# A change to a kernel

A Trainium2 kernel in raw Bass. Each change is traced through the code before it is run; then its result is given, and at the end why.

## The inputs

From the reference program:

~~~python
D_MODEL = 1024
BATCH = 1
SEQ = 512
DEPTH = 1
DEC_BATCH = 8
DEC_SEQ = 1
PAST_LEN = 4096
PAGE_SIZE = 128
D_A = D_MODEL
H_A = 8
DK_A = D_A // H_A
DV_A = D_A // H_A
D_B = D_MODEL
P_B = 64
H_B = D_B // P_B
N_STATE = 128
G_B = 2
CONV_W = 4
D_CONV_A = 2 * D_A
D_CONV_B = D_B + 2 * G_B * N_STATE
D_MIX = D_A + D_B
SPLIT_SIZES = (D_A, D_A, D_A, D_A, H_A, H_A, D_B, D_CONV_B, H_B)
D_PROJ = sum(SPLIT_SIZES)
CHUNK = 128
PEER_HEADS = 8
N_KEYS = 128
N_EXPERTS = N_KEYS * N_KEYS
D_KEY = 256
PEER_TOPK = 16
PEER_BLOCK = 256
EPS = 1e-6
kernel_name = 'hymba_mlstm_ssd_peer_step'
~~~

The reference program's inputs, by name, type and shape:

~~~text
x_prompt: float32 [1, 512, 1024]
x_sample: float32 [8, 1, 1024]
c_prompt: float32 [1, 1024]
c_sample: float32 [8, 1024]
state_mlstm_c: float32 [1, 8, 8, 128, 128]
state_mlstm_n: float32 [1, 8, 8, 128]
state_mlstm_m: float32 [1, 8, 8]
state_mlstm_conv: float32 [1, 8, 3, 2048]
state_ssm: float32 [1, 8, 16, 64, 128]
state_ssm_conv: float32 [1, 8, 3, 1536]
w_ada: float32 [1, 1024, 6144]
b_ada: float32 [1, 6144]
norm1_g: float32 [1, 1024]
norm2_g: float32 [1, 1024]
w_in: float32 [1, 1024, 6688]
mlstm_gate_b: float32 [1, 2, 8]
conv_a_w: float32 [1, 4, 2048]
conv_a_b: float32 [1, 2048]
mlstm_norm_g: float32 [1, 1024]
conv_b_w: float32 [1, 4, 1536]
conv_b_b: float32 [1, 1536]
dt_bias: float32 [1, 16]
a_log: float32 [1, 16]
d_skip: float32 [1, 16]
ssm_norm_g: float32 [1, 1024]
w_out: float32 [1, 2048, 1024]
peer_w_query: float32 [1, 1024, 2048]
peer_sub_keys: float32 [1, 2, 128, 128]
peer_u: float32 [1, 16384, 1024]
peer_v: float32 [1, 16384, 1024]
final_norm_g: float32 [1024]
~~~

## The kernel

This version passes the check below. Parts that the changes do not touch are left out, as marked.

~~~python
from contextlib import ExitStack
import concourse.bass as bass
from concourse import mybir
F32 = mybir.dt.float32
F32R = mybir.dt.float32r
BF16 = mybir.dt.bfloat16
U32 = mybir.dt.uint32
ALU = mybir.AluOpType
ACT = mybir.ActivationFunctionType
AX_X = mybir.AxisListType.X
P = 128
D = 1024
KD = D // P
T = 512
B = 8
N = T + B
HN = N // 2
L = 128
NC = T // L
H_A = 8
# ... lines 21 to 24 left out
NQ, NK, NV, NO, NZ, NX = 0, 8, 16, 24, 32, 40
# ... lines 26 to 39 left out
        self.engine, self.sem, self.n = engine, sem, 0
# ... lines 41 to 49 left out
    def sem(self, name):
        self.semaphores.append(self.nc.alloc_semaphore(name=name))
        return self.semaphores[-1]
# ... lines 53 to 56 left out
class Area:
    def __init__(self, nc, ctx, name, size):
        self.nc, self.name, self.views = nc, name, 0
        self.offset = -(-nc.sbuf_base // 32) * 32
        ctx.enter_context(nc.sbuf_tensor(name, [P, size], F32))
def carve(area, at, shape, dt=F32):
# ... lines 63 to 69 left out
class Modulation:
    GROUPS = 4
    def __init__(self, nc, S, cols):
        self.nc, self.S, self.cols = nc, S, cols
    def multiply(self, row_bank, w):
        per = KD // self.GROUPS
# ... lines 76 to 85 left out
        at = slice(first, first + n)
# ... lines 87 to 92 left out
        sem = ctx.sem
        self.nc, self.A, self.S, self.XH, self.XL, self.x_dram = nc, A, S, XH, XL, x_dram
# ... lines 95 to 100 left out
        self.hT = S.proj[:, SLOTS - KD:SLOTS, :]
        self.sums = pairs[1]
        self.ps = [banks[2], banks[3], pairs[0][:, 0, :], banks[0], banks[1], pairs[0][:, 1, :], pairs[1][:, 0, :], pairs[1][:, 1, :]]
# ... lines 104 to 136 left out
        A = self.A
        for tile, at, src in self.loads:
# ... lines 139 to 141 left out
        wv = A["w_ada"][0].rearrange("(k p) n -> p k n", p=P)
# ... lines 143 to 145 left out
        A, S = self.A, self.S
# ... lines 147 to 150 left out
        for at, col, n in ((0, IG0, 8), (32, IG0 + 8, 8), (64, DT0, 16)):
            sp.dma_start(S.wg[:, :, at:at + n], wi[:, :, col:col + n]).then_inc(self.small_in, 16)
        for row, src in enumerate((A["mlstm_gate_b"][0, 0], A["mlstm_gate_b"][0, 1])):
# ... lines 154 to 158 left out
        nc, S = self.nc, self.S
        own = Chain(pool, self.pool_own)
# ... lines 161 to 166 left out
        own(nc.gpsimd.affine_select(out=S.far[:, :], in_=S.far[:, :], compare_op=ALU.is_ge, fill=FAR,
                                    base=0, pattern=[[1, P]], channel_multiplier=-1))
    def vector(self, dve, own):
        nc, S, ps, V = self.nc, self.S, self.ps, self.nc.vector
# ... lines 171 to 219 left out
        nc, S, A = self.nc, self.S, self.nc.scalar.activation
# ... lines 221 to 227 left out
        own = Chain(act, self.act_own)
# ... lines 229 to 237 left out
        S, A = self.S, self.nc.scalar.activation
# ... lines 239 to 251 left out
        nc, S, ps = self.nc, self.S, self.ps
# ... lines 253 to 292 left out
        sem = ctx.sem
        self.nc, self.S, self.R, self.O, self.at = nc, S, R, O, 0
# ... lines 295 to 298 left out
        R.a, R.M = row(H_A), row(H_A)
        R.cum, R.dt = row(H_B), row(H_B)
# ... lines 301 to 314 left out
        self.acted, self.zeroed, self.rowed, self.columned, self.expanded, self.spread, self.act_own, self.pool_own, self.out_done = (
            sem(n + "_gate") for n in ("acted", "zeroed", "rowed", "columned", "expanded", "spread", "act_own", "pool_own", "out_done"))
# ... lines 317 to 321 left out
        own = Chain(pool, self.pool_own)
        own(self.nc.gpsimd.memset(self.pick, 0.0))
        for at in (0, 32):
# ... lines 325 to 328 left out
        nc, S, R = self.nc, self.S, self.R
# ... lines 330 to 341 left out
        nc, S, R = self.nc, self.S, self.R
        A = nc.scalar.activation
# ... lines 344 to 365 left out
        S, R, v = self.S, self.R, self.nc.vector
# ... lines 367 to 438 left out
        sem = ctx.sem
        self.nc, self.S, self.R, self.O, self.z_in = nc, S, R, O, z_in
# ... lines 441 to 451 left out
        self.X = [view((P, NC, L)) for _ in range(2)]
        self.E = [view((P, NC, L)) for _ in range(2)]
        self.so = view((P, 2, P))
        self.a, self.cb, self.py, self.px = banks
        self.m = {n: sem(n + "_ssd") for n in ("bc_in", "bc_out", "x_in", "x_out", "spread", "xs", "exps", "weighed", "y_in", "y_out", "inter_in", "state", "inter_out",
                                                "t_in", "t_out", "so_in", "so_ready", "o_done")}
        self.tok = lambda slot, c: S.proj[:, slot, c * L:(c + 1) * L]
    def tensor(self, pe, s, k):
        nc, S, m, HG = self.nc, self.S, self.m, self.HG
        tok, g = self.tok, s // 2
# ... lines 462 to 534 left out
        S, m, V, HG = self.S, self.m, self.nc.vector, self.HG
# ... lines 536 to 567 left out
        S, m = self.S, self.m
# ... lines 569 to 591 left out
        S, m, V, HG = self.S, self.m, self.nc.vector, self.HG
# ... lines 593 to 609 left out
def front_phase(nc, A, S, R, O, XH, XL, x_dram):
    per = 2
    cols = per * P
    wv = A["w_in"][0].rearrange("(k p) n -> p k n", p=P)
# ... lines 614 to 625 left out
    before = lambda n, act: sum(1 for i in range(n) if on_act[i] == act)
# ... lines 627 to 631 left out
    with Phase(nc) as ctx:
        sb = lambda n, s, d=F32: ctx.enter_context(nc.sbuf_tensor(f"{n}_in", s, d))
        wb = [sb(f"wb{i}", [P, KD, cols]) for i in range(2)]
        wH = [sb(f"wH{i}", [P, KD, P], F32R) for i in range(2)]
        wL = [sb(f"wL{i}", [P, KD, P], F32R) for i in range(2)]
        y = sb("y", [P, 2, T])
        ps = [ctx.enter_context(nc.psum_tensor(f"ps{i}_in", [P, 2, 512], F32)) for i in range(2)]
        banks = [ctx.enter_context(nc.psum_tensor(f"bank{i}_in", [P, 512], F32)) for i in range(4)]
        w_in = [ctx.sem(f"w_in{i}_in") for i in range(2)]
        high, low, product, by_act, by_dve, own_s, convd, used = (ctx.sem(f"{n}_in") for n in ("high", "low", "product", "by_act", "by_dve", "dve_own", "convd", "used"))
        X = Ssd(nc, S, R, O, ctx, 0, banks, by_act)
# ... lines 643 to 671 left out
        def _(act):
            own = Chain(act, G.act_own)
            def move_high(n):
                if n % per == 0:
                    act.wait_ge(w_in[n // per % 2], 16 * (n // (2 * per) + 1))
                if n >= 2:
                    act.wait_ge(product, n - 1)
                nc.scalar.activation(wH[n % 2][:, :, :], wb[n // per % 2][:, :, n % per * P:(n % per + 1) * P], ACT.Identity).then_inc(high, 1)
# ... lines 680 to 740 left out
        def _(pe):
            B0.tensor(pe)
            pe.wait_ge(low, 1)
            for k in range(KD):
                pe.wait_ge(B0.x_low, k + 1)
                for h in range(2):
                    tok = slice(h * HN, (h + 1) * HN)
# ... lines 748 to 754 left out
            for n in range(1, len(chunks)):
# ... lines 756 to 758 left out
                for h in range(2):
                    tok = slice(h * HN, (h + 1) * HN)
# ... lines 761 to 777 left out
        def _(dve):
            V = nc.vector
            own = Chain(dve, own_s)
            def conv(n, slot, raw, taps, stride, bias):
# ... lines 782 to 791 left out
                for j in (2, 1, 0):
                    d = 3 - j
                    last = V.scalar_tensor_tensor(out=yc[:, d:T], in0=x[:, 0:T - d], scalar=tap(j), in1=yc[:, d:T], op0=ALU.mult, op1=ALU.add)
# ... lines 795 to 816 left out
def mlstm_phase(nc, A, S, R, O):
    with Phase(nc) as ctx:
        sem = ctx.sem
# ... lines 820 to 823 left out
        kw = [sb(f"kw{i}", [P, NC, P]) for i in range(2)]
        X = [sb(f"x_ml{i}", [P, NC, L]) for i in range(2)]
        E = [sb(f"e_ml{i}", [P, NC, L]) for i in range(2)]
        C = sb("c_ml", [P, H_A, V1])
        ti = [sb(f"ti_ml{i}", [P, V1]) for i in range(2)]
        sq = [sb(f"sq_ml{i}", [P, NC, P]) for i in range(2)]
        den, r, mean, var = (sb(f"{n}_ml", [P, NC, H_A]) for n in ("den", "r", "mean", "var"))
        bank = lambda n: ctx.enter_context(nc.psum_tensor(n, [P, 512], F32))
        qk, st = ([bank(f"{n}{i}_ml") for i in range(2)] for n in ("qk", "st"))
# ... lines 833 to 838 left out
        tail_bank = [trk, trv, st[0], st[1]]
        wm_in = [sem(f"wm_in{i}_ml") for i in range(AHEAD)]
# ... lines 841 to 847 stand in the diff
        scored, turned, kv_ready, exps, xs, weighed, stepped, scaled_i, c_ready, num_ready = (
            sem(n + "_ml") for n in ("scored", "turned", "kv_ready", "exps", "xs", "weighed", "stepped", "scaled_i", "c_ready", "num_ready"))
        ones_set, squared, centred, var_ready, scored_var, rooted, factor, normed, hturned, hmoved, dve_own, act_own, n_out, o_done = (
            sem(n + "_ml") for n in ("ones_set", "squared", "centred", "var_ready", "scored_var", "rooted", "factor", "normed", "hturned", "hmoved", "dve_own", "act_own", "n_out", "out_done"))
        block = ctx.enter_context(nc.Block())
        q, k, v = (lambda h, c, s=s: S.proj[:, s + h, c * L:(c + 1) * L] for s in (NQ, NK, NV))
# ... lines 854 to 858 left out
        def _(pe):
            def prepare(h, part):
# ... lines 861 to 874 left out
                for c in range(NC):
                    src, to = (k, trk) if part == 2 else (v, trv)
# ... lines 877 to 938 left out
        def _(act):
            own = Chain(act, act_own)
            def keys_values(h):
# ... lines 942 to 945 left out
                for c in range(NC):
                    last = nc.scalar.activation(kw[h % 2][:, c, :], trk[:, c * L:(c + 1) * L], ACT.Copy, scale=col(c, 2, h))
# ... lines 948 to 956 left out
            def high(h):
                act.wait_ge(hmoved, h + 1)
                nc.scalar.activation(prompt(R.aH, h), S.proj[:, NQ + h, 0:T], ACT.Copy).then_inc(a_high, 1)
            def square(f):
                act.wait_ge(centred, f + 1)
                if f >= 2:
                    act.wait_ge(var_ready, f - 1)
                nc.scalar.activation(sq[f % 2][:, :, :], head(f), ACT.Square).then_inc(squared, 1)
            def root(g):
                act.wait_ge(scored_var, g + 1)
                own(nc.scalar.activation(pair(var, g), pair(var, g), ACT.Ln))
# ... lines 968 to 974 stand in the diff
            for h in range(H_A):
                if h + 1 < H_A:
                    keys_values(h + 1)
                g = h // 2 - 1
                for c in range(NC):
                    n = NC * h + c
                    if c:
# ... lines 982 to 984 left out
                        nc.scalar.activation(ti[n % 2][:, :], st[n % 2][:, 130:130 + V1], ACT.Copy, scale=col(c, 1, h)).then_inc(scaled_i, 1)
# ... lines 986 to 994 left out
                if h >= 6:
                    act.wait_ge(turned, H_A)
                    for k in range(4 * (h - 6), 4 * (h - 6) + 4):
                        nc.scalar.activation(prompt(R.zH, k), S.proj[:, NZ + k, 0:T], ACT.Copy).then_inc(z_high, 1)
# ... lines 999 to 1001 left out
            nc.scalar.activation(S.proj[:, 0:16, T:N], ys[:, 0:16, :], ACT.Silu)
# ... lines 1003 to 1017 stand in the diff
            v = nc.gpsimd
# ... lines 1019 to 1021 left out
            def low(h):
                pool.wait_ge(a_high, h + 1)
                v.tensor_tensor(prompt(R.aL, h), S.proj[:, NQ + h, 0:T], prompt(R.aH, h).bitcast(F32), ALU.subtract).then_inc(a_low, 1)
# ... lines 1025 to 1037 left out
            for k in range(4):
                pool.wait_ge(z_high, k + 1)
                v.tensor_tensor(prompt(R.zL, k), S.proj[:, NZ + k, 0:T], prompt(R.zH, k).bitcast(F32), ALU.subtract).then_inc(z_low, 1)
            scale(4)
            scale(5)
            for k in range(4, KD):
                pool.wait_ge(z_high, k + 1)
# ... lines 1045 to 1059 stand in the diff
            V = nc.vector
            for i in range(2):
                last = V.memset(va[i][:, :, P:V1], 1.0)
            last.then_inc(ones_set, 1)
            V.memset(row_bank, 0.0).then_inc(cleared, 1)
            def exponents(h):
# ... lines 1066 to 1068 left out
                for c in range(NC):
                    last = V.scalar_tensor_tensor(out=X[h % 2][:, c, :], in0=mb[:, c * L:(c + 1) * L], scalar=col(c, 0, h),
# ... lines 1071 to 1075 left out
            def denominators(g):
                dve.wait_ge(num_ready, NC * (2 * g + 2))
                last = num[:, :, 2 * g:2 * g + 2, P]
# ... lines 1079 to 1150 left out
        def _(sp):
            for key, old in (("conva", A["state_mlstm_conv"]), ("convb", A["state_ssm_conv"])):
                sp.dma_start(O["s_" + key][0, :, 0:2, :], old[0, :, 1:3, :]).then_inc(conv_out, 16)
# ... lines 1154 to 1157 left out
            for w, loaded in enumerate((w_first, w_second)):
                sp.wait_ge(m_product, MODS - 2 + 2 * w)
                sp.dma_start(R.raw[w], R.w_out_tile(w)).then_inc(loaded, 16)
            sp.wait_ge(c_ready, NC * H_A)
            sp.dma_start(O["p_c"][0, 0].rearrange("h d v -> d h v"), C[:, :, 0:P]).then_inc(o_done, 16)
            sp.wait_ge(n_out, 2)
# ... lines 1164 to 1172 stand in the diff
def out_phase(nc, A, S, R, O, x_dram):
    SQ, BUFS = 2, 4
# ... lines 1175 to 1186 stand in the diff
    T_YS = at_spread[2 * B - 1] + 1
    with Phase(nc) as ctx:
        sem = ctx.sem
# ... lines 1190 to 1195 stand in the diff
        vrow = sb("vrow", [SPLIT, D], F32R)
        brow = sb("brow", [SPLIT, 512], F32R)
        wk, qn, nd, hh, t1, t2 = (sb(f"{n}_sm", [P, B, H_A]) for n in ("wk", "qn", "nd", "hh", "t1", "t2"))
        dec, dt, yv, xd = (sb(f"{n}_sm", [P, KD, B]) for n in ("dec", "dt", "yv", "xd"))
        dsk = sb("dsk_sm", [P, KD])
# ... lines 1201 to 1205 left out
        po = [ctx.enter_context(nc.psum_tensor(f"po{i}_out", [P, 512], F32)) for i in range(2)]
        pv = [ctx.enter_context(nc.psum_tensor(f"pv{i}_sm", [P, 2, 512], F32)) for i in range(2)]
        pr = pv[1]
        ph = ctx.enter_context(nc.psum_tensor("ph_sm", [P, 512], F32))
        pm = ctx.enter_context(nc.psum_tensor("pm_sm", [P, 512], F32))
        m = {n: sem(n + "_sm") for n in ("zeroed", "highs", "gathered", "decayed", "in0", "in1", "in2", "in3", "turned", "rows", "spread", "updated", "read", "unit", "qn_in", "den_in", "num_in",
                                         "mean_in", "meant", "sq_in", "var_in", "var_out", "rooted", "n_in", "n_out", "o_done0", "o_done1", "o_done2", "o_done3", "o_done", "dve_own", "act_own")}
# ... lines 1213 to 1218 stand in the diff
        oc = O["s_c"][0].rearrange("b h d v -> d b h v")
        os_ = O["s_ssm"][0].rearrange("b (c a) p n -> (a p) b c n", a=2)
        wv = A["w_out"][0].rearrange("(k p) n -> p k n", p=P)
        x_sum, x_sq = S.proj[:, NX + 8, 0:T], [S.proj[:, NX + 9 + i, 0:T] for i in range(2)]
        at_evict = {8 * (n // 2) + 6 + 2 * (n % 2): n for n in range(KD)}
        units = [(a, b, SQ * u) for a, b in ((cv, oc), (sv, os_)) for u in range(NU)]
        sample_of = lambda k: S.proj[:, (NQ + k if k < KD else NZ + k - KD), T:N]
        @block.sync
        def _(sp):
# ... lines 1228 to 1237 stand in the diff
                if u >= BUFS:
                    sp.wait_ge(m[f"o_done{i}"], 16 * SQ)
                for b in range(SQ):
                    sp.dma_start(st[i][:, b], src[:, b0 + b]).then_inc(m[f"in{i}"], 16)
            for u in range(NU):
# ... lines 1243 to 1249 left out
                if t in LOAD_STATE:
                    load_state(LOAD_STATE[t])
# ... lines 1252 to 1259 stand in the diff
        def _(pool):
            def move_low(v):
                pool.wait_ge(e["high"], v - 1)
                blocked = lambda t: t.rearrange("p (a b) n -> p a b n", a=2)
                nc.gpsimd.tensor_tensor(wL[v % 2], blocked(raw[v // 2 % 2][:, :, v % 2 * P:(v % 2 + 1) * P]), wH[v % 2].bitcast(F32), ALU.subtract).then_inc(e["low"], 1)
            def decay(u):
                pool.wait_ge(m[f"in{u % BUFS}"], 16 * SQ * (u // BUFS + 1))
                if u == 0:
                    pool.wait_ge(e["homes"], 2)
                if u == NU:
                    pool.wait_ge(m["gathered"], 1)
                for b in range(SQ):
                    s = SQ * (u % NU) + b
                    factor = ba[:, :, 4 + s] if u < NU else dec[:, :, s]
                    last = nc.gpsimd.tensor_tensor(st[u % BUFS][:, b], st[u % BUFS][:, b], bcast(factor, 2, P), ALU.mult)
# ... lines 1275 to 1287 left out
        def _(pe):
# ... lines 1289 to 1333 left out
            for t in range(HALVES):
# ... lines 1335 to 1337 left out
                if t == T_DEN:
                    pe.wait_ge(m["qn_in"], 1)
                    nc.tensor.matmul(pm[:, 64:128], S.ones[:, :], flat(qn[:, :, :]), start=True, stop=True).then_inc(m["den_in"], 1)
                    nc.tensor.transpose(ph[0:64, 0:P], S.n0[:, :], S.ident[:, :]).then_inc(m["n_in"], 1)
# ... lines 1342 to 1347 left out
                if t == T_YS + 2:
                    pe.wait_ge(e["z_sq"], 1)
                    for k in range(KD):
                        mm = nc.tensor.matmul(pm[:, 256:256 + B], S.ones[:, :], xd[:, k, :], start=(k == 0), stop=(k == KD - 1))
# ... lines 1352 to 1362 stand in the diff
                    nc.tensor.matmul(po[0][:, :], S.ones[:, :], x_sum, start=True, stop=True).then_inc(e["x_sum"], 1)
            pe.wait_ge(e["s_rows"], 1)
# ... lines 1365 to 1368 left out
        def _(act):
            own = Chain(act, m["act_own"])
            copy = lambda out, x: nc.scalar.activation(out, x, ACT.Copy)
            def move_high(v):
                if v >= 4:
                    act.wait_ge(w_in[v // 2 % 2], 16 * (v // 4))
                act.wait_ge(e["product"], v - 1)
                copy(wH[v % 2], raw[v // 2 % 2][:, :, v % 2 * P:(v % 2 + 1) * P].rearrange("p (a b) n -> p a b n", a=2)).then_inc(e["high"], 1)
# ... lines 1377 to 1412 left out
        def _(dve):
# ... lines 1414 to 1416 left out
            perm = lambda t: t.rearrange("p h b -> p b h")
# ... lines 1418 to 1421 left out
            V.tensor_copy(ba[:, :, :], S.ba)
            own(V.tensor_copy(bb[:, :, :], S.bb))
            dve.sem_inc(e["homes"], 1)
            dve.wait_ge(m["highs"], 1)
            V.tensor_tensor(vrow[32:32 + B, :].rearrange("p (a n) -> p a n", a=2), pr[0:B, :, :],
                            vrow[0:B, :].bitcast(F32).rearrange("p (a n) -> p a n", a=2), ALU.subtract)
# ... lines 1428 to 1449 stand in the diff
                dve.wait_ge(m["spread"], s + 1)
                for h in range(H_A):
                    last = V.scalar_tensor_tensor(out=st[u][:, b, h, :], in0=pv[s % 2][:, h // 4, h % 4 * P:h % 4 * P + P], scalar=wk[:, s, h:h + 1],
                                                  in1=st[u][:, b, h, :], op0=ALU.mult, op1=ALU.add)
                last.then_inc(m["read"], 1)
                if b == SQ - 1:
                    dve.wait_ge(m["read"], s + 1)
                    dve.sem_inc(m["unit"], 1)
            def ssd(s):
                u, b = divmod(s, SQ)
                dve.wait_ge(m["decayed"], NU + u + 1)
                dve.wait_ge(m["spread"], B + s + 1)
                for c in range(KD):
                    g = c // 4
                    last = V.scalar_tensor_tensor(out=st[u][:, b, c, :], in0=pv[s % 2][:, 0, g * P:(g + 1) * P], scalar=xd[:, c, s:s + 1],
                                                  in1=st[u][:, b, c, :], op0=ALU.mult, op1=ALU.add)
                own(last)
                for c in range(KD):
                    g = c // 4
                    last = V.tensor_tensor_reduce(out=junk[:, c, :], in0=pv[s % 2][:, 0, 256 + g * P:256 + (g + 1) * P], in1=st[u][:, b, c, :],
# ... lines 1470 to 1480 left out
            for t in range(HALVES + 1):
                v = t // 2 - 1
                if t >= 2 and t % 2 == 0 and v // 2 % 2:
                    evict(2 * (v // 4) + v % 2)
# ... lines 1485 to 1490 stand in the diff
                    own(V.tensor_copy(flat(nd[:, :, :]), pm[:, 64:128]))
                    own(V.scalar_tensor_tensor(out=nd[:, :, :], in0=nd[:, :, :], scalar=-1.0, in1=nd[:, :, :], op0=ALU.mult, op1=ALU.max))
                    own(V.tensor_tensor(nd[:, :, :], nd[:, :, :], perm(ba[:, :, 20:28]), ALU.max))
# ... lines 1494 to 1525 left out
            own(V.tensor_tensor(xd[:, :, :], ph[:, 0:KD * B].rearrange("p (k b) -> p k b", b=B), S.mod[:, 16:16 + KD, 1:9], ALU.mult))
            V.tensor_tensor(S.xT[:, :, T:N], S.xT[:, :, T:N], xd[:, :, :], ALU.add)
NB = [TOPK // (a + 1) for a in range(TOPK)]
NCAND = sum(NB)
LOW = -3.0e38
TB = 32
NTB = T // TB
# ... lines 1533 to 1548 stand in the diff
        rs = sb("rs", [P, B])
        sq = sb("sq", [P, KD, B])
        ps = [ctx.enter_context(nc.psum_tensor(f"ps{i}_query", [P, 2, 512], F32)) for i in range(2)]
        pt = ctx.enter_context(nc.psum_tensor("pt_query", [P, 2, 512], F32))
        pm = ctx.enter_context(nc.psum_tensor("pm_query", [P, 512], F32))
        w_in = [sem(f"w_in{i}_query") for i in range(2)]
        q = {n: sem(n + "_query") for n in ("high", "low", "product", "evicted", "shuffled", "scaled_dve", "scaled_pool", "gains", "x_high", "shifted", "x_low", "s_sq", "s_sum", "s_scaled",
                                            "s_rooted", "s_shifted", "s_high", "s_low", "s_turned", "s_row", "s_out", "dve_own", "act_own")}
        block = ctx.enter_context(nc.Block())
        sample = hT[:, :, T:N]
# ... lines 1559 to 1566 stand in the diff
                    sp.wait_ge(q["s_row"], 1)
                    sp.dma_start(sample_rows, rows[:, :]).then_inc(q["s_out"], 16)
                    sp.wait_ge(q["x_low"], KD)
                    for dst, src in ((PH_, XH), (PL_, XL)):
                        for a in range(4):
                            for g in range(4):
                                sp.dma_start(dst[32 * a:32 * a + 32, g::4, :].bitcast(F32),
                                             src[32 * g:32 * g + 32, 2 * a:2 * a + 2, 0:T].bitcast(F32)).then_inc(q["shuffled"], 16)
            sp.wait_ge(q["shuffled"], 16 * 32)
            sp.wait_ge(q["s_out"], 16)
        @block.gpsimd
# ... lines 1578 to 1587 stand in the diff
        @block.scalar
        def _(act):
# ... lines 1590 to 1600 stand in the diff
                    act.wait_ge(q["scaled_pool"], BY_POOL.index(k) + 1)
# ... lines 1602 to 1609 stand in the diff
                    A_(rs[:, :], rs[:, :], ACT.Exp, scale=-0.5).then_inc(q["s_rooted"], 1)
                    move_high(1)
            act.wait_ge(q["s_shifted"], 1)
            A_(XH[:, :, T:N], sample, ACT.Copy).then_inc(q["s_high"], 1)
            for n in range(2, CHUNKS):
                move_high(n)
                if n == 3:
                    act.wait_ge(q["s_turned"], 1)
                    A_(halves(rows[:, :]), pt[0:B, :, :], ACT.Copy).then_inc(q["s_row"], 1)
        @block.tensor
        def _(pe):
            pe.wait_ge(q["s_sq"], 1)
# ... lines 1622 to 1640 stand in the diff
                        mm = nc.tensor.transpose(pt[0:B, k // 4, k % 4 * P:k % 4 * P + P], hT[:, k, T:N], S.ident[:, :])
                    mm.then_inc(q["s_turned"], 1)
        @block.vector
        def _(dve):
            own = Chain(dve, q["dve_own"])
            V = nc.vector
            V.tensor_tensor(sq[:, :, :], x_s, x_s, ALU.mult).then_inc(q["s_sq"], 1)
            for k in range(KD):
                if k not in BY_POOL:
                    V.tensor_tensor(hT[:, k, 0:T], S.xT[:, k, 0:T], S.rb[:, 0:T], ALU.mult).then_inc(q["scaled_dve"], 1)
# ... lines 1651 to 1665 left out
                V.tensor_tensor(XL[:, k, 0:T], hT[:, k, 0:T], XH[:, k, 0:T].bitcast(F32), ALU.subtract).then_inc(q["x_low"], 1)
# ... lines 1667 to 1672 left out
            V.tensor_tensor(XL[:, :, T:N], sample, XH[:, :, T:N].bitcast(F32), ALU.subtract).then_inc(q["s_low"], 1)
# ... lines 1674 to 1677 left out
class TopK:
    def __init__(self, nc, S, work, at, rows, H):
        self.nc, self.S, self.H, self.rows, self.end = nc, S, H, rows, at
        self.hit = self.part(work, H * TOPK, NCAND)
        self.wk = self.hit.rearrange("p a b -> p (a b)")[:, 0:2 * H * NKEY].rearrange("p (l k) -> p l k", k=NKEY)
# ... lines 1683 to 1698 left out
    def best_of(self, own, half, values, work, top, idx, lists):
        V = self.nc.vector
        at = slice(8 * half, 8 * half + 8)
        src = work if half else values
        for l in lists:
            last = V.max(top[:, l, at], src[:, l, :])
        own(last)
        for l in lists:
            last = V.max_index(idx[:, l, at], top[:, l, at], src[:, l, :])
            if not half:
                last = V.match_replace(work[:, l, :], top[:, l, at], src[:, l, :], LOW)
# ... lines 1710 to 1714 left out
        V, n, H = self.nc.vector, self.rows, self.H
# ... lines 1716 to 1736 left out
        at = self.half_of(part)
# ... lines 1738 to 1744 left out
        V = self.nc.vector
# ... lines 1746 to 1748 left out
        V = self.nc.vector
# ... lines 1750 to 1752 left out
    def numbers(self, own, part=None):
        at = self.half_of(part)
        own(self.nc.vector.reduce_sum(self.ei[:, at], self.hit[:, at, :], AX_X))
    def experts(self, own, row, column):
        V = self.nc.vector
# ... lines 1758 to 1762 left out
class Hidden:
    def __init__(self, nc, A, S, ctx, pa, hidden_dram):
        sb = lambda n, s, d=F32: ctx.enter_context(nc.sbuf_tensor(f"{n}_hid", s, d))
        self.nc, self.S, self.dram, self.pa = nc, S, hidden_dram, pa
# ... lines 1767 to 1774 left out
        self.turned, self.high, self.low, self.hidden, self.gelued = (ctx.sem(f"{n}_hid") for n in ("turned", "high", "low", "hidden", "gelued"))
# ... lines 1776 to 1788 left out
    def move_high(self, act, u):
        act.wait_ge(self.turned, u + 1)
        if u >= 2:
            act.wait_ge(self.hidden, u - 1)
        self.nc.scalar.activation(self.utH[:, u % 2], self.ut[:, u % 2], ACT.Copy).then_inc(self.high, 1)
# ... lines 1794 to 1815 left out
def quads_by_unit():
# ... lines 1817 to 1824 left out
    first = [sum(counts[:u]) for u in range(UNITS + 1)]
    assert first[UNITS] == T // 4 and extra >= 0
    return [range(first[u], first[u + 1]) for u in range(UNITS)]
def expert_phase(nc, A, S, O, qry, gates, hidden_dram, sample_rows):
# ... lines 1829 to 1835 left out
    with Phase(nc) as ctx:
        sem = ctx.sem
        banks = ctx.enter_context(nc.psum_tensor("bank", [P, 8, 512], F32))
        bank = [banks[:, i, :] for i in range(8)]
        quad = [b.rearrange("p (a n) -> p a n", n=P) for b in bank]
        H = Hidden(nc, A, S, ctx, bank[6:8], hidden_dram)
# ... lines 1842 to 1844 left out
        at = KS.end
# ... lines 1846 to 1852 left out
        us, xs = rows[0:2], rows[2:4]
# ... lines 1854 to 1860 left out
        sq = [carve(work, 13312 + 512 * i, (P, T)) for i in range(2)]
# ... lines 1862 to 1869 left out
        wH = [carve(sc, 4096, (P, JG, T), F32R), H.utH[:, :, :, :].rearrange("p a k n -> p (a k n)").rearrange("p (a b) -> p a b", b=T)]
        wL = [carve(sc, 6144, (P, JG, T), F32R), H.utL[:, :, :, :].rearrange("p a k n -> p (a k n)").rearrange("p (a b) -> p a b", b=T)]
        keys_in, keys_t, keys_s, gathered, scored, kept = (sem(n + "_sc") for n in ("keys_in", "keys_t", "keys_s", "gathered", "scored", "kept"))
# ... lines 1873 to 1876 left out
        v_high, v_low, weighted, w_high, w_low, mixed = (sem(n + "_v") for n in ("high", "low", "weighted", "w_high", "w_low", "mixed"))
# ... lines 1878 to 2349 left out
def program(nc, A, O, gates, hidden_dram):
    S, R = Buffers(), Buffers()
    with ExitStack() as whole:
# ... lines 2353 to 2355 left out
        S.ident = sb(whole, "ident", [P, P])
        S.ones = sb(whole, "ones", [P, P])
        S.iota = sb(whole, "iota", [P, P])
        S.vec = sb(whole, "vec", [P, NVEC])
        S.mod = sb(whole, "mod", [P, 48, 9])
        S.rb = sb(whole, "rb", [P, N])
# ... lines 2362 to 2367 stand in the diff
            S.wg = sb(mixers, "wg", [P, KD, 96])
            S.col = sb(mixers, "col", [H_B, 5])
# ... lines 2370 to 2382 left out
            with ExitStack() as ctx:
                hH = sb(ctx, "hH_in", [P, KD, N], F32R)
                hL = sb(ctx, "hL_in", [P, KD, N], F32R)
# ... lines 2386 to 2394 left out
            with ExitStack() as ctx:
                R.wstage = Area(nc, ctx, "wstage", 4096)
                R.raw = [carve(R.wstage, 2048 * i, (P, KD, 2 * P)) for i in range(2)]
                parts = carve(S.projarea, NX * N, (P, 12, N), F32R)
                quads = lambda at: parts[:, at:at + 2, 0:T].rearrange("p a (b n) -> p a b n", n=P)
# ... lines 2400 to 2405 stand in the diff
        sample_rows = nc.dram_tensor("sample_rows_dram", (B, D), F32, kind="Internal").ap()
        with ExitStack() as experts:
            S.sel = sb(experts, "sel", [P, 3, N])
            S.pH = sb(experts, "pH", [P, KD, T], F32R)
            S.pL = sb(experts, "pL", [P, KD, T], F32R)
            S.area = Area(nc, experts, "area", NC * 16 * NKEY)
            S.sc = carve(S.area, 0, (P, NC, 16, NKEY))
            S.scS = sb(experts, "scS", [PH * B, 2, NKEY])
            S.work = Area(nc, experts, "work", WORK)
            qry = carve(S.work, 0, (P, 16, N))
            with ExitStack() as ctx:
# ... lines 2417 to 2423 stand in the diff
        "mlstm_norm_g", "conv_b_w", "conv_b_b", "dt_bias", "a_log", "d_skip", "ssm_norm_g", "w_out", "peer_w_query",
        "peer_sub_keys", "peer_u", "peer_v", "final_norm_g"]
# ... lines 2426 to 2448 left out
~~~

## The check

Each version is built for the chip and then run in the instruction-level simulator with its race detector on. The run must end, and the outputs must be finite and agree with the reference within bounds. A version can fail by a data race, a semaphore race, a deadlock, NaN or inf, wrong values, a read of memory that it has not written, or a refusal by the build. The simulator fills memory that was never written with NaN and refuses most reads of bytes that still belong to an earlier tile.

## Change 1, to the kernel above

~~~diff
--- before.py
+++ after.py
@@ -841,7 +841,7 @@
         cleared, m_product, mrows_out, mturned = (sem(n + "_ml") for n in ("cleared", "m_product", "mrows_out", "mturned"))
         wa = A["w_ada"][0].rearrange("(k p) n -> p k n", p=P)
         ys, yt = sb("ys_conv", [P, 28, B]), sb("yt_conv", [P, 28, B])
-        tail = lambda g, n: S.proj[0:11, NX + g:NX + g + n, 0:512]
+        tail = [t[0:11].rearrange("p c n -> p (c n)") for t in (X[0], X[1], E[0], E[1], kw[0], kw[1], sq[0])]
         conv_own, sampled, z_high, a_high, z_low, a_low, tailed, rowed, conv_out, w_first, w_second, w_high = (
             sem(n + "_ml") for n in ("conv_own", "sampled", "z_high", "a_high", "z_low", "a_low", "tailed", "rowed", "conv_out", "w_first", "w_second", "w_high"))
         prompt = lambda t, k: t[:, k, 0:T]
@@ -968,7 +968,9 @@
                 nc.scalar.activation(pair(var, g), pair(var, g), ACT.Exp, scale=-0.5).then_inc(rooted, 1)
             def tail_row(g):
                 act.wait_ge(tailed, g + 1)
-                nc.scalar.activation(tail(g, 1)[:, 0, :], tail_bank[g % 4][0:11, :], ACT.Copy).then_inc(rowed, 1)
+                if g == 6:
+                    act.wait_ge(var_ready, H_A)
+                nc.scalar.activation(tail[g], tail_bank[g % 4][0:11, :], ACT.Copy).then_inc(rowed, 1)
             act.wait_ge(ones_set, 1)
             keys_values(0)
             exponentials(0)
@@ -1003,15 +1005,14 @@
             nc.scalar.activation(S.proj[:, NX:NX + 12, T:N], ys[:, 16:28, :], ACT.Silu).then_inc(sampled, 1)
             high(4)
             high(5)
+            act.wait_ge(w_first, 16)
+            for v in range(2):
+                nc.scalar.activation(R.wH[v], R.raw[0][:, :, v * P:(v + 1) * P].rearrange("p (a b) n -> p a b n", a=2), ACT.Copy).then_inc(w_high, 1)
             root(3)
             for g in range(7):
                 tail_row(g)
             high(6)
             high(7)
-            act.wait_ge(conv_out, 16 * 6)
-            act.wait_ge(w_first, 16)
-            for v in range(2):
-                nc.scalar.activation(R.wH[v], R.raw[0][:, :, v * P:(v + 1) * P].rearrange("p (a b) n -> p a b n", a=2), ACT.Copy).then_inc(w_high, 1)
         @block.gpsimd
         def _(pool):
             own = Chain(pool, conv_own)
@@ -1045,15 +1046,15 @@
                 v.tensor_tensor(prompt(R.zL, k), S.proj[:, NZ + k, 0:T], prompt(R.zH, k).bitcast(F32), ALU.subtract).then_inc(z_low, 1)
             low(2)
             low(3)
+            for u in range(2):
+                pool.wait_ge(w_high, u + 1)
+                v.tensor_tensor(R.wL[u], R.raw[0][:, :, u * P:(u + 1) * P].rearrange("p (a b) n -> p a b n", a=2), R.wH[u].bitcast(F32), ALU.subtract)
             scale(6)
             scale(7)
             pool.wait_ge(sampled, 2)
             v.tensor_scalar(S.proj[:, NK:NK + 8, T:N], S.proj[:, NK:NK + 8, T:N], KSCALE, None, ALU.mult)
             for h in range(4, H_A):
                 low(h)
-            for u in range(2):
-                pool.wait_ge(w_high, u + 1)
-                v.tensor_tensor(R.wL[u], R.raw[0][:, :, u * P:(u + 1) * P].rearrange("p (a b) n -> p a b n", a=2), R.wH[u].bitcast(F32), ALU.subtract)
         @block.vector
         def _(dve):
             own = Chain(dve, dve_own)
@@ -1164,9 +1165,10 @@
             sp.dma_start(O["p_n"][0, 0], S.nrow).then_inc(o_done, 16)
             sp.wait_ge(rowed, 7)
             for key, n, at in (("conva", 4, 0), ("convb", 3, 4)):
-                sp.dma_start(O["p_" + key][0, 0].rearrange("j (g n) -> j g n", n=512), tail(at, n)[0:3]).then_inc(conv_out, 16)
-                sp.dma_start(O["s_" + key][0, :, 2, :].rearrange("b (g n) -> b g n", n=512), tail(at, n)[3:11]).then_inc(conv_out, 16)
-            sp.wait_ge(conv_out, 16 * 6)
+                for g in range(n):
+                    sp.dma_start(O["p_" + key][0, 0, :, g * 512:(g + 1) * 512], tail[at + g][0:3]).then_inc(conv_out, 16)
+                    sp.dma_start(O["s_" + key][0, :, 2, g * 512:(g + 1) * 512], tail[at + g][3:11]).then_inc(conv_out, 16)
+            sp.wait_ge(conv_out, 16 * 16)
             sp.wait_ge(o_done, 32)
             sp.wait_ge(w_first, 16)
             sp.wait_ge(w_second, 16)
@@ -1175,12 +1177,12 @@
     NU = B // SQ
     HALVES, UNITS_OUT = 32, 16
     SPREAD = {1 + s: s for s in range(B)}
-    SPREAD.update({10 + 7 * j // 5: B + j for j in range(B)})
+    SPREAD.update({12 + 7 * j // 5: B + j for j in range(B)})
     at_spread = {s: t for t, s in SPREAD.items()}
     NUMERATOR = {4 + 2 * u: u for u in range(NU)}
     STORE = {5 + 2 * u: u for u in range(NU)}
     STORE.update({at_spread[B + SQ * u + SQ - 1] + 1: NU + u for u in range(NU)})
-    DECAY = {max(at_spread[SQ * u] - 4, -1 - (u == 0)): u for u in range(2 * NU)}
+    DECAY = {max(at_spread[SQ * u] - (4 if u < NU else 2), -1 - (u == 0)): u for u in range(2 * NU)}
     LOAD_STATE = {7 + 2 * u: NU + u for u in range(NU)}
     LOAD_W = {4 * w - 7: w for w in range(3, 10)}
     T_DEN, T_MEAN, T_VAR, T_HEADS = 11, 14, 17, 19
@@ -1190,6 +1192,7 @@
         sb = lambda n, s, d=F32: ctx.enter_context(nc.sbuf_tensor(n, s, d))
         raw, wH, wL = R.raw, R.wH, R.wL
         wide = [carve(R.wstage, 2048 * i, (P, 2, D)) for i in range(2)]
+        tile_of = lambda w: st[w - 10][:, :, :, :].rearrange("p b h n -> p b (h n)") if 10 <= w < 14 else wide[w % 2]
         ba, bb = sb("ba_out", [P, H_A, 28]), sb("bb_out", [P, H_B, 21])
         pick = sb("pick_out", [SPLIT, H_B], F32R)
         st = [sb(f"state{i}", [P, SQ, 8, P]) for i in range(BUFS)]
@@ -1213,6 +1216,7 @@
         e = {n: sem(n + "_out") for n in ("high", "low", "product", "evicted", "homes", "x_in", "z_sq", "z_sum", "z_scaled", "z_rooted", "samples", "s_product", "s_rows", "s_turned",
                                           "squared", "added", "x_sum", "x_scaled")}
         w_in = [sem(f"w_in{i}_out") for i in range(2)]
+        wide_in = [sem(f"wide_in{i}_out") for i in range(8)]
         block = ctx.enter_context(nc.Block())
         cv = A["state_mlstm_c"][0].rearrange("b h d v -> d b h v")
         sv = A["state_ssm"][0].rearrange("b (c a) p n -> (a p) b c n", a=2)
@@ -1228,10 +1232,14 @@
             def load_w(w):
                 if 3 <= w < 10:
                     sp.wait_ge(e["low"], 2 * (w - 2))
-                if w >= 10:
-                    sp.wait_ge(e["s_product"], w - 9)
-                tile, src = (raw[w % 2], R.w_out_tile(w)) if w < 8 else (wide[w % 2], wv[:, 2 * (w - 8):2 * (w - 7), :])
-                sp.dma_start(tile, src).then_inc(w_in[w % 2], 16)
+                if 10 <= w < 14:
+                    sp.wait_ge(m[f"o_done{w - 10}"], 2 * 16 * SQ)
+                if w >= 14:
+                    sp.wait_ge(e["s_product"], w - 13)
+                if w < 8:
+                    sp.dma_start(raw[w % 2], R.w_out_tile(w)).then_inc(w_in[w % 2], 16)
+                else:
+                    sp.dma_start(tile_of(w), wv[:, 2 * (w - 8):2 * (w - 7), :]).then_inc(wide_in[w - 8], 16)
             def load_state(u):
                 src, _, b0 = units[u]
                 i = u % BUFS
@@ -1252,8 +1260,9 @@
             for w in range(10, 16):
                 load_w(w)
             sp.wait_ge(m["n_out"], 1)
+            sp.dma_start(R.wq, R.wq_src).then_inc(m["o_done"], 16)
             sp.dma_start(O["s_n"][0].rearrange("b h d -> (b h) d"), nrow[:, :]).then_inc(m["o_done"], 16)
-            sp.wait_ge(m["o_done"], 16)
+            sp.wait_ge(m["o_done"], 32)
             for i in range(BUFS):
                 sp.wait_ge(m[f"o_done{i}"], 2 * 16 * SQ)
         @block.gpsimd
@@ -1352,11 +1361,11 @@
                     mm.then_inc(e["z_sum"], 1)
             pe.wait_ge(e["samples"], 1)
             for w in range(8, 16):
-                pe.wait_ge(w_in[w % 2], 16 * (w // 2))
+                pe.wait_ge(wide_in[w - 8], 16)
                 for i in range(2):
                     k = 2 * (w - 8) + i
                     for c in range(2):
-                        mm = nc.tensor.matmul(pv[0][0:B, c, :], sample_of(k), wide[w % 2][:, i, c * 512:(c + 1) * 512], start=(k == 0), stop=(k == 2 * KD - 1))
+                        mm = nc.tensor.matmul(pv[0][0:B, c, :], sample_of(k), tile_of(w)[:, i, c * 512:(c + 1) * 512], start=(k == 0), stop=(k == 2 * KD - 1))
                 mm.then_inc(e["s_product"], 1)
                 if w == 10:
                     pe.wait_ge(e["added"], KD - 1)
@@ -1428,22 +1437,24 @@
             V.tensor_tensor(brow[32:32 + B, :], ph[0:B, :], brow[0:B, :].bitcast(F32), ALU.subtract).then_inc(m["rows"], 1)
             kT, qT = (perm(S.proj[:, s:s + 8, T:N]) for s in (NK, NQ))
             own(V.tensor_tensor(wk[:, :, :], kT, perm(ba[:, :, 12:20]), ALU.mult))
-            n0 = S.n0[:, :].rearrange("p (b h) -> p b h", b=B)
-            own(V.tensor_tensor(n0, n0, perm(ba[:, :, 4:12]), ALU.mult))
-            own(V.tensor_tensor(n0, n0, wk[:, :, :], ALU.add))
-            V.tensor_tensor(qn[:, :, :], n0, qT, ALU.mult).then_inc(m["qn_in"], 1)
-            for a in range(2):
-                ps = slice(64 * a, 64 * a + 64)
-                V.tensor_copy(dec[ps], bb[ps, a::2, 4:12])
-                V.tensor_copy(dt[ps], bb[ps, a::2, 12:20])
-                last = V.tensor_copy(dsk[ps], bb[ps, a::2, 20])
-            last.then_inc(m["gathered"], 1)
             xs = S.proj[:, NX:NX + KD, T:N]
             zs = S.proj[:, NZ:NZ + KD, T:N]
             dve.wait_ge(m["rows"], 1)
-            dve.wait_ge(m["gathered"], 1)
-            own(V.memset(yv[:, :, :], 0.0))
-            own(V.tensor_tensor(xd[:, :, :], dt[:, :, :], xs, ALU.mult))
+            def gather():
+                for a in range(2):
+                    ps = slice(64 * a, 64 * a + 64)
+                    V.tensor_copy(dec[ps], bb[ps, a::2, 4:12])
+                    V.tensor_copy(dt[ps], bb[ps, a::2, 12:20])
+                    last = V.tensor_copy(dsk[ps], bb[ps, a::2, 20])
+                last.then_inc(m["gathered"], 1)
+            def norms():
+                n0 = S.n0[:, :].rearrange("p (b h) -> p b h", b=B)
+                own(V.tensor_tensor(n0, n0, perm(ba[:, :, 4:12]), ALU.mult))
+                own(V.tensor_tensor(n0, n0, wk[:, :, :], ALU.add))
+                V.tensor_tensor(qn[:, :, :], n0, qT, ALU.mult).then_inc(m["qn_in"], 1)
+                dve.wait_ge(m["gathered"], 1)
+                own(V.memset(yv[:, :, :], 0.0))
+                own(V.tensor_tensor(xd[:, :, :], dt[:, :, :], xs, ALU.mult))
             def heads(s):
                 u, b = divmod(s, SQ)
                 dve.wait_ge(m["decayed"], u + 1)
@@ -1485,6 +1496,10 @@
                 if t in SPREAD:
                     s = SPREAD[t]
                     (heads if s < B else ssd)(s % B)
+                if t == 3:
+                    gather()
+                if t == 8:
+                    norms()
                 if t == T_DEN + 1:
                     dve.wait_ge(m["den_in"], 1)
                     dve.wait_ge(m["num_in"], NU)
@@ -1533,16 +1548,17 @@
 JG = 4
 NG = NKEY // JG
 UNITS = NKEY
-def query_phase(nc, A, S, XH, XL, hT, qry, PH_, PL_, buffers, sample_rows):
+def query_phase(nc, A, S, XH, XL, hT, qry, PH_, PL_, buffers, sample_rows, first):
     per = 2
     cols = per * P
     CHUNKS = 2 * PH
     wv = A["peer_w_query"][0].rearrange("(k p) n -> p k n", p=P)
-    BY_POOL = (1, 3, 5, 6, 7)
+    BY_POOL = (2, 4, 5, 7)
     with Phase(nc) as ctx:
         sb = lambda n, s: ctx.enter_context(nc.sbuf_tensor(f"{n}_query", s, F32))
         sem = ctx.sem
         wb = [carve(buffers, 2048 * i, (P, KD, cols)) for i in range(2)]
+        raw = lambda n: (first if n < per else wb[n // per % 2])[:, :, n % per * P:(n % per + 1) * P]
         wH = [carve(buffers, 4096 + 1024 * i, (P, KD, P), F32R) for i in range(2)]
         wL = [carve(buffers, 6144 + 1024 * i, (P, KD, P), F32R) for i in range(2)]
         rows = sb("rows", [B, D])
@@ -1559,8 +1575,8 @@
         x_s = S.xT[:, :, T:N]
         @block.sync
         def _(sp):
-            for p in range(CHUNKS // per):
-                if p >= 2:
+            for p in range(1, CHUNKS // per):
+                if p >= 3:
                     sp.wait_ge(q["low"], per * (p - 1))
                 sp.dma_start(wb[p % 2], wv[:, :, p * cols:(p + 1) * cols]).then_inc(w_in[p % 2], 16)
                 if p == 3:
@@ -1578,10 +1594,10 @@
         def _(pool):
             def move_low(n):
                 pool.wait_ge(q["high"], n + 1)
-                nc.gpsimd.tensor_tensor(wL[n % 2], wb[n // per % 2][:, :, n % per * P:(n % per + 1) * P], wH[n % 2].bitcast(F32), ALU.subtract).then_inc(q["low"], 1)
+                nc.gpsimd.tensor_tensor(wL[n % 2], raw(n), wH[n % 2].bitcast(F32), ALU.subtract).then_inc(q["low"], 1)
             for k in BY_POOL:
                 nc.gpsimd.tensor_tensor(hT[:, k, 0:T], S.xT[:, k, 0:T], S.rb[:, 0:T], ALU.mult).then_inc(q["scaled_pool"], 1)
-                if k == BY_POOL[2]:
+                if k == BY_POOL[0]:
                     move_low(0)
             for n in range(1, CHUNKS):
                 move_low(n)
@@ -1590,11 +1606,13 @@
             own = Chain(act, q["act_own"])
             A_ = nc.scalar.activation
             def move_high(n):
-                if n % per == 0:
-                    act.wait_ge(w_in[n // per % 2], 16 * (n // (2 * per) + 1))
+                p = n // per
+                if p and n % per == 0:
+                    act.wait_ge(w_in[p % 2], 16 * ((p + 1) // 2))
                 if n >= 2:
                     act.wait_ge(q["product"], n - 1)
-                A_(wH[n % 2], wb[n // per % 2][:, :, n % per * P:(n % per + 1) * P], ACT.Copy).then_inc(q["high"], 1)
+                A_(wH[n % 2], raw(n), ACT.Copy).then_inc(q["high"], 1)
+            move_high(0)
             act.wait_ge(q["gains"], 1)
             for k in range(KD):
                 if k in BY_POOL:
@@ -1602,8 +1620,6 @@
                 else:
                     act.wait_ge(q["scaled_dve"], sum(1 for i in range(k + 1) if i not in BY_POOL))
                 A_(XH[:, k, 0:T], hT[:, k, 0:T], ACT.Identity, bias=S.mod[:, 24 + k, 0:1], scale=S.gs[:, k, 0:1]).then_inc(q["x_high"], 1)
-                if k == 2:
-                    move_high(0)
                 if k == 4:
                     act.wait_ge(q["s_scaled"], 1)
                     own(A_(rs[:, :], rs[:, :], ACT.Ln))
@@ -1622,19 +1638,21 @@
             for k in range(KD):
                 mm = nc.tensor.matmul(pm[:, 0:B], S.ones[:, :], sq[:, k, :], start=(k == 0), stop=(k == KD - 1))
             mm.then_inc(q["s_sum"], 1)
-            for n in range(CHUNKS):
-                pe.wait_ge(q["low"], n + 1)
-                if n >= 2:
+            for n, h in [(0, 0), (1, 0), (0, 1), (1, 1)] + [(n, h) for n in range(2, CHUNKS) for h in range(2)]:
+                if h == 0:
+                    pe.wait_ge(q["low"], n + 1)
+                if h == 0 and n >= 2:
                     pe.wait_ge(q["evicted"], n - 1)
-                for h in range(2):
-                    tok = slice(h * HN, (h + 1) * HN)
-                    if n == 0 and h == 1:
-                        pe.wait_ge(q["s_low"], 1)
-                    for k in range(KD):
-                        if n == 0 and h == 0:
-                            pe.wait_ge(q["x_low"], k + 1)
-                        for p, (a, b) in enumerate(((wH, XH), (wH, XL), (wL, XH))):
-                            mm = nc.tensor.matmul(ps[n % 2][:, h, 0:HN], a[n % 2][:, k, :], b[:, k, tok], start=(k == 0 and p == 0), stop=(k == KD - 1 and p == 2))
+                if n == 0 and h == 1:
+                    pe.wait_ge(q["s_low"], 1)
+                tok = slice(h * HN, (h + 1) * HN)
+                for k in range(KD):
+                    if n == 0 and h == 0:
+                        pe.wait_ge(q["x_low"], k + 1)
+                    for p, (a, b) in enumerate(((wH, XH), (wH, XL), (wL, XH))):
+                        mm = nc.tensor.matmul(ps[n % 2][:, h, 0:HN], a[n % 2][:, k, :], b[:, k, tok], start=(k == 0 and p == 0), stop=(k == KD - 1 and p == 2))
+                if h == 0:
+                    continue
                 mm.then_inc(q["product"], 1)
                 if n == 1:
                     for k in range(KD):
@@ -2362,6 +2380,8 @@
         S.gs = sb(whole, "gs", [P, KD, 9])
         S.xarea = Area(nc, whole, "xarea", KD * N)
         S.xT = carve(S.xarea, 0, (P, KD, N))
+        wq_at = -(-(nc.sbuf_base + 4 * KD * B) // 32) * 32
+        wq = nc.alloc_sbuf_tensor_at("wq_first", [P, KD, 2 * P], F32, offset=wq_at)[:, :, :]
         x_dram = nc.dram_tensor("x_spill_dram", (P, KD * N), F32, kind="Internal").ap()
         with ExitStack() as mixers:
             S.far = sb(mixers, "far", [P, P])
@@ -2400,6 +2420,7 @@
                 R.wH, R.wL = [quads(2 * i) for i in range(2)], [quads(4 + 2 * i) for i in range(2)]
                 w_out = A["w_out"][0].rearrange("(k p) n -> p k n", p=P)
                 R.w_out_tile = lambda w: w_out[:, KD * (w % 2):KD * (w % 2) + KD, 2 * P * (w // 2):2 * P * (w // 2 + 1)]
+                R.wq, R.wq_src = wq, A["peer_w_query"][0].rearrange("(k p) n -> p k n", p=P)[:, :, 0:2 * P]
                 mlstm_phase(nc, A, S, R, O)
                 out_phase(nc, A, S, R, O, x_dram)
         S.accs = sb(whole, "accs", [P, KD, B])
@@ -2417,7 +2438,7 @@
                 hH = sb(ctx, "hH", [P, KD, N], F32R)
                 hL = sb(ctx, "hL", [P, KD, N], F32R)
                 h2T = sb(ctx, "h2T", [P, KD, N])
-                query_phase(nc, A, S, hH, hL, h2T, qry, S.pH, S.pL, S.area, sample_rows)
+                query_phase(nc, A, S, hH, hL, h2T, qry, S.pH, S.pL, S.area, sample_rows, wq)
             expert_phase(nc, A, S, O, qry, gates, hidden_dram, sample_rows)
 _INS = ["x_prompt", "x_sample", "c_prompt", "c_sample", "state_mlstm_c", "state_mlstm_n", "state_mlstm_m", "state_mlstm_conv",
         "state_ssm", "state_ssm_conv", "w_ada", "b_ada", "norm1_g", "norm2_g", "w_in", "mlstm_gate_b", "conv_a_w", "conv_a_b",
~~~

### Trace

1. Hunks in order.
- `tail` becomes seven 11-row views over `X[0..1]`, `E[0..1]`, `kw[0..1]`, `sq[0]`; formerly `S.proj` slots from NX.
- `tail_row(6)` gains a `var_ready` wait of 8.
- ACT writes `R.wH` before `root(3)`, and its `conv_out` wait goes.
- Pool writes `R.wL` before `scale(6)`.
- SP issues one DMA pair per group, with final count 16*16.
- `SPREAD` and `DECAY` times shift.
- `tile_of` places w=10..13 in `st[0..3]`; `wide_in` gives one semaphore per tile 8..15.
- `R.wq` is loaded at the end of `out_phase`.
- DVE's work moves into `gather` (t=3) and `norms` (t=8).
- Query: chunk pair 0 comes from `first`; `BY_POOL`, `move_high(0)` and PE's order of halves change.
- `wq` is allocated at a fixed offset.

2. Tail views. Each buffer is [P,4,128], so `t[0:11].rearrange("p c n -> p (c n)")` is [11,512], equal to `tail_bank[g % 4][0:11, :]`. Can ACT overwrite `X`, `E` or `kw` while they are in use? `root(3)` comes first and waits `scored_var` 4, which needs the variances of heads 6 and 7. Those follow `centred`, which follows the numerators. Matmuls complete in program order, so PE's earlier reads of `X` and `kw` precede that increment, and DVE's use of `E` precedes the matmuls. The hidden DVE lines cannot be checked for a later scratch use.

3. `sq[0]` was last written by `square(6)`. The throttle `var_ready, f - 1` for slot f shows that count f+1 frees head f. Count 8 covers heads 6 and 7, and eight squares can supply eight increments. Tail 6 is ordered.

4. Tail DMAs. For conva, g=0..3 gives columns 0:2048 = D_CONV_A; for convb, g=0..2 gives 0:1536 = 1024+512. Sources [3,512] and [8,512] match `[0, 0, :, ...]` and `[0, :, 2, ...]`. Two initial DMAs plus 7*2 make 16, and the wait is 16*16. `rowed` 7 precedes the reads.

5. The removed `conv_out` wait protected NX slots read by the tail DMAs from `R.wH`. The tail no longer lives there. `R.wH` covers NX..NX+3 and `R.wL` NX+4..NX+7, columns 0:T only. The `sampled` activation writes T:N, which is disjoint. Any hidden prompt reader of NX between the old and new places is left out.

6. Does the earlier order cycle? Pool passes `scale(4)`, `scale(5)`, `low(2)`, `low(3)`, then waits `w_high`. ACT reaches `w_high` after `high(5)`, which needs only scales 0..5. `w_first` needs `m_product` of MODS-2, whose PE place is left out. `scale(6)` comes after `w_high`, and ACT runs `root(3)` after producing it. No printed cycle exists.

7. Output schedule. The second spreads fall at t=12,13,14,16,17,19,20,21 and `T_YS` = 22. STORE gets 5,7,9,11 and 14,17,20,22, with no duplicates. DECAY gets -2,-1,1,3 and 10,12,15,18, all distinct. LOAD_STATE is 7,9,11,13, so unit 4 loads at 7 and decays at 10, and unit 7 loads at 13 and decays at 18. The z sum at `T_YS + 2` = 24 stays below 32.

8. Moved DVE work. Decay 4 (t=10) waits `gathered`, raised at t=3. `qn_in` is raised at t=8 and PE waits for it at T_DEN=11. `xd` and `yv` are set at t=8, and the first `ssd` is at t=12. `norms` uses `wk` only after `own(...)` at the top. `n0` is updated before PE's transpose at 11, which sits behind the `qn_in` wait.

9. Big weight tiles. `st[i]` is [P,2,8,128], viewed as [P,2,1024], equal to the source slice. Tile 10 waits `o_done0` of 64 = two units of two DMAs of 16. Are all increments needed for that value? Four DMAs times 16 is 64, so yes. Is DVE's reduction over `st[u]` finished by then? The store follows the unit signal, if `ssd` closes as `heads` does (`dve.sem_inc(m["unit"], 1)`); its end and the store's wait are left out.

10. Tiles 8 and 9 keep their `low` waits: w=8 waits 12, which covers v=12 and 13 of tile 6; w=9 waits 14. Tile 14 reuses `wide[0]` after `s_product` 1 (tile 8); tile 15 reuses `wide[1]` after 2. Each tile has its own semaphore, and PE waits 16. `w_in` now counts only w=2..7, and `16 * (v // 4)` asks 16,16,32,32,48,48 for those tiles. SP issues 10..15 after its loop, so PE can progress through 8 and 9 once `samples` comes.

11. `wq` bytes. With b as the base, it covers b+256 to b+8448. In the mixers scope that range lies over `S.far` (512 bytes), `S.wg` (3072), `S.col` and unseen tensors. The load is issued after `load_w(15)`, hence after `s_product` 2, and after `n_out`. That places it after `samples` and the n-state path. `S.far` serves the front and mLSTM work, and `S.wg` the front work. Which tensors fill the last 4.8 KB is left out; `S.proj` inside it would be the danger.

12. After mixers, `S.accs` takes 8*8*4 = 256 bytes, matching `4 * KD * B`. `S.sel` takes 6240 bytes from b+256, so `wq` runs 1952 bytes into `S.pH`. `pH` is written by the shuffle DMAs at p=3, after `q["low"]` 4. That count covers Pool's reads of chunks 0 and 1, and each followed ACT's `high`. The completion wait `m["o_done"], 32` covers both final DMAs, so `first` is written before the query phase. No printed query line writes `sel`.

13. Query loads. p=1 and p=2 go unwaited to `wb[1]` and `wb[0]`. p=3 waits `low` 4, freeing chunks 2 and 3; p=4 waits 6. ACT waits 16*((p+1)//2): p=1→16, p=2→16, p=3→32, p=4→32, p=7→64. DMAs per slot match: `w_in[1]` gets 4, `w_in[0]` gets 3 (p=6→48). Two DMAs in flight on one semaphore would need two loads of one slot, and the `low` wait prevents that, since ACT has already waited for the earlier one.

14. PE order (0,0),(1,0),(0,1),(1,1). Chunk 1 needs `low` 2: ACT issues `move_high(1)` at k=4 with no product wait, and Pool follows. (0,1) needs `s_low`, which depends on no product. `product` rises at (0,1) and (1,1), so reuse of `wH[0]` at n=2 follows both halves. Accumulation groups use separate banks, `ps[n % 2][:, h, ...]`, so an interleaved `start` clears nothing of another group.

15. `BY_POOL` = (2,4,5,7): `BY_POOL.index(k) + 1` gives 1..4. `move_low(0)` follows k=2, and `high` 1 comes from ACT's first instruction, before `gains`. No cycle arises. Operands stay in SBUF for Pool.

16. Weighing: no printed fault was found. The riskiest access is `R.wq` over old mixers memory; `sp.wait_ge(m["n_out"], 1)` behind `load_w(15)` orders it, and `low` 4 closes the other end. The remaining doubt lies in left-out readers, where a data race would be the likely failure. The forecast is a pass.

Verdict before the run: it passes the check (chance of passing: 73 in 100).

### Result

The version passed the check. It also gave the right result on a Trainium2 chip.

## Why change 1 passed

A near version failed with a semaphore race:

~~~text
SemaphoreRace: PE (I-7094) waits for semaphore $152 wide_in0_out >= 16, which can be met by SP (I-6451) (incremented it to 16) and also by SP (I-6459) (incremented it to 32): on hardware the wait may pass after either.
~~~

From that version to this one:

~~~diff
--- before.py
+++ after.py
@@ -1194,5 +1194,4 @@
         wide = [carve(R.wstage, 2048 * i, (P, 2, D)) for i in range(2)]
         tile_of = lambda w: st[w - 10][:, :, :, :].rearrange("p b h n -> p b (h n)") if 10 <= w < 14 else wide[w % 2]
-        lane = lambda w: (w - 8) % 4
         ba, bb = sb("ba_out", [P, H_A, 28]), sb("bb_out", [P, H_B, 21])
         pick = sb("pick_out", [SPLIT, H_B], F32R)
@@ -1218,5 +1217,5 @@
                                           "squared", "added", "x_sum", "x_scaled")}
         w_in = [sem(f"w_in{i}_out") for i in range(2)]
-        wide_in = [sem(f"wide_in{i}_out") for i in range(4)]
+        wide_in = [sem(f"wide_in{i}_out") for i in range(8)]
         block = ctx.enter_context(nc.Block())
         cv = A["state_mlstm_c"][0].rearrange("b h d v -> d b h v")
@@ -1241,5 +1240,5 @@
                     sp.dma_start(raw[w % 2], R.w_out_tile(w)).then_inc(w_in[w % 2], 16)
                 else:
-                    sp.dma_start(tile_of(w), wv[:, 2 * (w - 8):2 * (w - 7), :]).then_inc(wide_in[lane(w)], 16)
+                    sp.dma_start(tile_of(w), wv[:, 2 * (w - 8):2 * (w - 7), :]).then_inc(wide_in[w - 8], 16)
             def load_state(u):
                 src, _, b0 = units[u]
@@ -1363,5 +1362,5 @@
             pe.wait_ge(e["samples"], 1)
             for w in range(8, 16):
-                pe.wait_ge(wide_in[lane(w)], 16 * ((w - 8) // 4 + 1))
+                pe.wait_ge(wide_in[w - 8], 16)
                 for i in range(2):
                     k = 2 * (w - 8) + i
~~~

The easiest place to break was the count PE uses for the wide weight tiles. In the kernel before the change, load w ≥ 10 waited `e["s_product"], w - 9`, so each reload of a slot followed PE's use of the tile that had raised the same semaphore. Now tiles 10 to 13 go into `st[w - 10]` and wait only `m[f"o_done{w - 10}"]`. That orders them after a state store, not after PE's wait for tile 8 or 9.

The near version had `lane = lambda w: (w - 8) % 4`, so tiles 8 and 12 both raised `wide_in[0]`. Tile 12 waits `o_done2` at 64, which depends neither on PE having passed its wait for tile 8 nor on the load of tile 8 having raised the semaphore to 16. The message shows it: PE (I-7094) waits `wide_in0_out >= 16`, and both SP (I-6451), raising it to 16, and SP (I-6459), raising it to 32, can meet it. With `lane`, only the loads of tiles 8 and 12 raise `wide_in[0]`, so these are those two loads.

This version gives `wide_in[w - 8]` one DMA per semaphore, and PE waits 16, so only that load can satisfy the wait. The rule comes from the message and the Trainium skill's DMA page: with two DMAs in flight on one semaphore, a later one's increments can fill the count before the earlier has landed.

The trace in hindsight. Step 10 decided it: "Each tile has its own semaphore, and PE waits 16". It did not spell out that `o_done2` leaves tile 12 unordered both with the wait for tile 8 and with the increments of tile 8's load, so the reason was stated but its danger was not.



Steps 2, 5, 6, 9 and 11 rested on left-out lines: DVE's use of `E`, readers of the NX slots, where `m_product` rises, the end of `ssd`, and the tensors under the end of `wq`. The pass leaves no fault there that the checker detects. Step 16 named `R.wq` as the riskiest access; the only failing run shown points to `wide_in` instead.

To carry over. When a load's wait is moved from the consumer's progress to some other event, check whether two loads that raise one semaphore can now be in flight before the consumer's first wait; if so, and that wait counts only one of them, give each its own semaphore or order the later load after that wait.
